# A change to a kernel

A Trainium2 kernel in Tile. Each change is traced through the code before it is run; then its result is given, and at the end why.

## The inputs

From the reference program:

~~~python
D_MODEL = 2048
BATCH = 1
SEQ = 512
DEPTH = 1
MIX_WIDTH = D_MODEL
GROUP_WIDTH = MIX_WIDTH // 2
ML_HEADS = 4
ML_HEAD_DIM = GROUP_WIDTH // ML_HEADS
RET_HEADS = 4
RET_HEAD_DIM = GROUP_WIDTH // RET_HEADS
SB_HEADS = 16
SB_HEAD_DIM = D_MODEL // SB_HEADS
CHUNK = 128
Q_BLOCK = 128
CONV_WIDTH = 4
FFN_HIDDEN = -(-8 * D_MODEL // (3 * 256)) * 256
IN0_WIDTH = 8 * GROUP_WIDTH + 2 * ML_HEADS
ROPE_BASE = 10000.0
EPS = 1e-6
kernel_name = "hybrid_mlstm_retention_stickbreaking_block"
_drawn_inputs = setup_inputs
def setup_inputs(seed: int = 0) -> dict:
    key = jax.random.key(seed)
    ks = jax.random.split(key, 24)
    f32 = jnp.float32
    dense = lambda k, fi, fo: jax.random.normal(k, (fi, fo), f32) * (fi ** -0.5)
    gain = lambda k, n: 1.0 + 0.02 * jax.random.normal(k, (n,), f32)
    b_gates0 = jnp.concatenate([
        0.1 * jax.random.normal(ks[3], (ML_HEADS,), f32),
        jnp.linspace(3.0, 6.0, ML_HEADS, dtype=f32) + 0.1 * jax.random.normal(ks[4], (ML_HEADS,), f32),
    ])
    return {
        "x": jax.random.normal(ks[0], (BATCH, SEQ, D_MODEL), f32),
        "norm_mix0": gain(ks[1], D_MODEL),
        "w_in0": dense(ks[2], D_MODEL, IN0_WIDTH),
        "b_gates0": b_gates0,
        "w_conv0": jax.random.normal(ks[5], (CONV_WIDTH, 2 * GROUP_WIDTH), f32) * (CONV_WIDTH ** -0.5),
        "g_ml0": gain(ks[6], GROUP_WIDTH),
        "g_ret0": gain(ks[7], GROUP_WIDTH),
        "w_out0": dense(ks[8], MIX_WIDTH, D_MODEL),
        "norm_ffn0": gain(ks[9], D_MODEL),
        "w_gu0": dense(ks[10], D_MODEL, 2 * FFN_HIDDEN),
        "w_down0": dense(ks[11], FFN_HIDDEN, D_MODEL),
        "norm_mix1": gain(ks[12], D_MODEL),
        "w_qkv1": dense(ks[13], D_MODEL, 3 * D_MODEL),
        "w_out1": dense(ks[14], D_MODEL, D_MODEL),
        "norm_ffn1": gain(ks[15], D_MODEL),
        "w_gu1": dense(ks[16], D_MODEL, 2 * FFN_HIDDEN),
        "w_down1": dense(ks[17], FFN_HIDDEN, D_MODEL),
        "final_norm": gain(ks[18], D_MODEL),
    }
def setup_inputs(seed=0):
    import zlib
    import numpy as np
    out = dict(_drawn_inputs(seed))
    spreads = {}
    factors = {'g_ml0': 7.412, 'g_ret0': 7.071, 'norm_ffn0': 4.227, 'final_norm': 2.843}
    for name, (base, spread) in spreads.items():
        noise = np.random.default_rng([zlib.crc32(name.encode()), seed]).standard_normal(out[name].shape)
        drawn = base * np.exp(spread * noise) if base else spread * noise
        out[name] = __import__('jax').numpy.asarray(drawn.astype(out[name].dtype))
    for name, factor in factors.items():
        out[name] = (out[name] * factor).astype(out[name].dtype)
    return out
~~~

## The kernel

This version passes the check below. Parts that the changes do not touch are left out, as marked.

~~~python
from contextlib import ExitStack
import numpy as np
import concourse.bacc as bacc
import concourse.bass as bass
import concourse.tile as tile
from concourse import mybir
from concourse._compat import with_exitstack
from concourse.bass_utils import run_bass_kernel_spmd
from concourse.masks import make_identity
F32 = mybir.dt.float32
F32R = mybir.dt.float32r
AF = mybir.ActivationFunctionType
ALU = mybir.AluOpType
P = 128
D = 2048
T = 512
KT = D // P
GW = 1024
NH = 4
HD = 256
CH = 128
NC = T // CH
CONV = 4
WOFF = (0, 512, 896, 1152, 1280)
FF = 5632
FT = FF // P
EPS = 1e-6
MASKED = 1.0e30
# ... lines 29 to 35 stand in the diff
    wp = ctx.enter_context(tc.tile_pool(name="wp", bufs=3))
    dram = ctx.enter_context(tc.tile_pool(name="dram", bufs=1, space=bass.MemoryType.DRAM))
    rp = ctx.enter_context(tc.tile_pool(name="rp", bufs=10, side="right"))
    accs = []
    ident = const.tile([P, P], F32, name="ident")
# ... lines 41 to 47 stand in the diff
    nc.scalar.copy(warm, mhalf)
    def r4(shape, dtype=F32):
        return rp.tile(shape, dtype, name="r4")
    pairs = []
    def res(m):
        return pairs[m % 8][:, m // 8, :]
    def weight(src):
        raw = wp.tile([P, WU], F32, name="raw")
        nc.sync.dma_start(out=raw, in_=src)
        return split(raw)
    def split(raw, hi=None, lo=None):
        if hi is None:
            hi, lo = wp.tile([P, WU], F32R, name="whi"), wp.tile([P, WU], F32R, name="wlo")
        nc.scalar.copy(hi, raw)
        nc.vector.tensor_tensor(out=lo, in0=raw, in1=hi.bitcast(F32), op=ALU.subtract)
        return hi, lo
    def mm3(acc, wh, wl, xh, xl, first, last):
        nc.tensor.matmul(acc, wh, xh, start=first, stop=False)
        nc.tensor.matmul(acc, wh, xl, start=False, stop=False)
        nc.tensor.matmul(acc, wl, xh, start=False, stop=last)
    def halves(pool, t, bufs):
        hi = pool.tile([P, T], F32R, name="hi", bufs=bufs)
        lo = pool.tile([P, T], F32R, name="lo", bufs=bufs)
        nc.scalar.copy(hi, t)
# ... lines 72 to 78 stand in the diff
            for i, sq in enumerate(squares):
                nc.tensor.matmul(col[:, c:c + 1], sq[:, c * P:(c + 1) * P], ones[:, 0:1], start=(c + i == 0),
                                 stop=(c == n - 1 and i == len(squares) - 1), skip_group_check=True)
        rs = const.tile([P, n], F32, name="rs")
        nc.vector.tensor_scalar(out=rs, in0=col, scalar1=1.0 / D, scalar2=EPS, op0=ALU.mult, op1=ALU.add)
        nc.gpsimd.tensor_tensor(out=rs, in0=rs, in1=mhalf[:, 0:n], op=ALU.pow)
        diag = work([P, n, P])
        for c in range(n):
            nc.vector.tensor_scalar_mul(diag[:, c, :], ident, rs[:, c:c + 1])
        row = psp.tile([P, n * P], F32, name="aux", bufs=aux_bufs)
        nc.tensor.matmul(row, ones, diag.rearrange("p c n -> p (c n)"), start=True, stop=True)
        if not copy:
            return row, rs
        rb = const.tile([P, n * P], F32, name="rb")
        nc.scalar.copy(rb, row)
# ... lines 94 to 101 stand in the diff
            for n in range(2):
                acc = acc_tile()
                for k in range(4):
                    mm3(acc, wh[:, n, k, :], wl[:, n, k, :], parts[k][0], parts[k][1], k == 0, k == 3)
                r = res(q + 8 * n)
# ... lines 107 to 115 stand in the diff
            nc.vector.tensor_tensor(out=out[:, :, 1, :], in0=src, in1=out[:, :, 0, :].bitcast(F32), op=ALU.subtract)
        def sums(q):
            a21, a11, a22, a12 = (ts[q][:, i, :] for i in range(4))
            s = r4([P, 4, HT])
            s1, s2, s3, s4 = (s[:, i, :] for i in range(4))
            nc.vector.tensor_sub(s1, a21, a22)
# ... lines 122 to 155 stand in the diff
                ks = slice(k * P, (k + 1) * P)
                last = k == KT // 2 - 1
                small = (acc[:, 0, :], wl[:, ks], cbs[k][:, c, 0, :])
                if last:
                    nc.tensor.matmul(*small, start=False, stop=False, skip_group_check=not first)
                nc.tensor.matmul(acc, wh[:, ks], cbs[k][:, c, :, :], start=(first and k == 0), stop=last,
                                 skip_group_check=not first)
                if not last:
                    nc.tensor.matmul(*small, start=False, stop=False, skip_group_check=not first)
        def block(i, s, raw):
            nc.sync.dma_start(out=raw, in_=src[i, s])
            return raw
        def added(x, y):
# ... lines 169 to 174 stand in the diff
        b22 = block(1, 1, r4([P, WU]))
        a, b, c = (psp.tile([P, 2, HT], F32, name=n) for n in ("a", "b", "c"))
        one = ep.tile([P, 2, 2, HT], F32, name="e4")
        two = ep.tile([P, 2, 2, HT], F32, name="e4")
        wa, wb = split(b11), split(b21)
        last = KT // 2 - 1 if j == 0 else KT // 2
        product(a, wa, A11, True, range(last))
        product(b, wb, A12, True, range(last))
        product(a, wa, A11, True, range(last, KT // 2))
        nc.scalar.copy(one[:, 1], a)
        product(b, wb, A12, True, range(last, KT // 2))
        yield
        nc.vector.tensor_add(one[:, 1], one[:, 1], b)
        q1 = added(b11, b12)
        t2 = added(q1, b22)
        product(a, split(t2), S2, False)
        nc.scalar.copy(two[:, 1], a)
        t4 = added(t2, b21)
        product(c, split(q1), S1, True)
        nc.scalar.copy(two[:, 0], c)
        t3 = added(b12, b22)
        if between is not None:
            between()
        product(a, split(t3), S3, False)
        nc.vector.tensor_sub(two[:, 0], two[:, 0], a)
        product(c, split(b22), S4, False)
# ... lines 201 to 229 stand in the diff
            rv = raw.rearrange("p (k c) -> p k c", c=P)
            ks = slice(s * KT // 2, (s + 1) * KT // 2)
            for i in range(2):
                nc.gpsimd.tensor_copy(rv[:, :, 32 * i:32 * i + NH], gw[:, ks, i * NH:(i + 1) * NH])
            both = ep.tile([P, KT // 2, P], F32R, name="e4")
            nc.scalar.copy(both, rv)
# ... lines 236 to 274 stand in the diff
                nc.sync.dma_start(out=pd[n, :, e, :].rearrange("p (h t) -> p h t", h=2), in_=t)
            def done(one, two):
                x, y = one[:, :, 0, :], two[:, :, 0, :]
                if kind in (4, 5):
                    cos, sin = by_half(cst[:, 0, :]), by_half(cst[:, 1, :])
# ... lines 280 to 287 left out
                elif kind not in (2, 6):
                    for t in (x, y):
                        nc.vector.tensor_mul(t, t, norm[0])
                        if kind in (3, 7):
                            nc.scalar.activation(t, t, AF.Sigmoid if kind == 3 else AF.Silu)
# ... lines 293 to 375 stand in the diff
            vt = load(n)
            v = hp.tile([P, NC, HD + 1], F32, name="v", bufs=2)
            nc.gpsimd.memset(v[:, :, HD:HD + 1], 1.0)
            for e in range(2):
                tp = psh.tile([P, T], F32, name="tp", bufs=2)
                for i in range(NC):
                    nc.tensor.transpose(out=tp[:, i * CH:(i + 1) * CH], in_=vt[:, e, i * CH:(i + 1) * CH], identity=ident)
                for i in range(NC):
                    nc.scalar.activation(v[:, i, e * P:(e + 1) * P], tp[:, i * CH:(i + 1) * CH], AF.Copy,
# ... lines 385 to 391 stand in the diff
        def conv_silu(n, n0, name):
            x = load(n)
            z = hp.tile([P, 2, T], F32, name="z4", bufs=2)
            for e in range(2):
                wk = lambda j: wc[:, j, n0 + e:n0 + e + 1]
                nc.scalar.activation(z[:, e, :], x[:, e, :], AF.Copy, scale=wk(3))
                for j in (2, 1, 0):
                    sh = 3 - j
                    nc.vector.scalar_tensor_tensor(out=z[:, e, sh:], in0=x[:, e, 0:T - sh], scalar=wk(j),
# ... lines 401 to 408 stand in the diff
                for e in range(2):
# ... lines 410 to 417 stand in the diff
                take(j, num)
        def finish(h, hn, g0, gate, pool):
            parts = []
            for e in range(2):
                tp = psh.tile([P, T], F32, name="tp", bufs=2)
                for i in range(NC):
                    nc.tensor.transpose(out=tp[:, i * CH:(i + 1) * CH], in_=hn[:, i, e * P:(e + 1) * P], identity=ident)
                y = hp.tile([P, T], F32, name="y", tag="z", bufs=2)
                g = g0 + 2 * h + e
                nc.vector.scalar_tensor_tensor(out=y, in0=tp, scalar=gv[:, g:g + 1], in1=gate[:, e, :],
# ... lines 428 to 445 stand in the diff
                    if j < NC - 1:
                        nxt = hp.tile([P, 1], F32, name="bias", bufs=4)
# ... lines 448 to 471 stand in the diff
            ga = load(28 + h)
            dec = hp.tile([P, NC * CH], F32, name="dec", tag="dm", bufs=2)
# ... lines 474 to 515 stand in the diff
        norm = []
        def hidden(j):
            def done(gate, up):
# ... lines 519 to 574 stand in the diff
            total = ep.tile([P, 2, HT], F32, name="e4")
            def after(q):
                r = pairs[q][:, :, ts]
                sq = total if q == 0 else ep.tile([P, 2, HT], F32, name="e4")
                nc.scalar.activation(sq, r, AF.Square)
# ... lines 580 to 587 left out
                    acc = psd.tile([P, 2, HT], F32, name="mm", bufs=4)
# ... lines 589 to 599 left out
            row, _ = rms(lambda shape: ep.tile(shape, F32, name="e4"), psd, [total[:, n, :] for n in range(2)], 2, False)
# ... lines 601 to 615 left out
    mask = np.where(diff >= 0, 0.0, MASKED).astype(f)
    return dict(cs=cs, mask=mask, decay=dec.astype(f))
def _lay_out(i):
    c = np.ascontiguousarray
    def k_major(w):
        k, n = w.shape
        return w.reshape(k // P, P, n // P, P)
    def grouped(w):
# ... lines 624 to 631 stand in the diff
    return dict(
        xT=c(np.asarray(i["x"])[0].T),
        w_in=tiles.reshape(32, 2, 2, P, WU),
# ... lines 635 to 641 stand in the diff
    )
def kernel(**inputs):
    arrays = {**_lay_out(inputs), **_tables()}
    nc = bacc.Bacc("TRN2", target_bir_lowering=False, num_devices=1)
    args = {n: nc.dram_tensor(f"in_{n}", a.shape, mybir.dt.from_np(a.dtype), kind="ExternalInput").ap()
# ... lines 647 to 649 left out
        trunk(tc, outT=outT, **args)
    r = run_bass_kernel_spmd(nc, [{f"in_{n}": a for n, a in arrays.items()}], core_ids=[0])
    return np.ascontiguousarray(r.results[0]["outT"].T)[None]
~~~

## The check

Each version is built for the chip and then run in the instruction-level simulator with its race detector on. The run must end, and the outputs must be finite and agree with the reference within bounds. A version can fail by a data race, a semaphore race, a deadlock, NaN or inf, wrong values, a read of memory that it has not written, or a refusal by the build. The simulator fills memory that was never written with NaN and refuses most reads of bytes that still belong to an earlier tile. Tile gives a tile its slot at its first write; tiles of one tag take their slots in the order in which the code first writes them, while other ready work may be reordered; a deadlock over slots is found when the kernel is built.

## Change 1, to the kernel above

~~~diff
--- before.py
+++ after.py
@@ -29,7 +29,7 @@
 WU = 1024
 HT = T // 2
 @with_exitstack
-def trunk(ctx: ExitStack, tc: tile.TileContext, xT, w_in, w_gate, w_out, w_gu, w_down,
+def trunk(ctx: ExitStack, tc: tile.TileContext, xT, w_in, w_gate, w_out, w_gu, w_down, w_pairs,
           vec, b_gates, w_conv, cs, mask, decay, outT):
     nc = tc.nc
     const = ctx.enter_context(tc.tile_pool(name="const", bufs=1))
@@ -41,7 +41,8 @@
     make_identity(nc, ident)
     ones = const.tile([P, P], F32, name="ones")
     nc.vector.memset(ones, 1.0)
-    mhalf = const.tile([P, NC], F32, name="mhalf")
+    small = const.tile([P, 2 * NC], F32, name="small")
+    mhalf, bg = small[:, 0:NC], small[0:36, NC:NC + 1]
     nc.vector.memset(mhalf, -0.5)
     gv = const.tile([P, 64], F32, name="gv")
     warm = const.tile([P, NC], F32, name="warm")
@@ -72,7 +73,7 @@
         nc.vector.tensor_tensor(out=lo, in0=t, in1=hi.bitcast(F32), op=ALU.subtract)
         return hi, lo
     def acc_tile():
-        return accs[-1].tile([P, T], F32, name="mm", bufs=4)
+        return accs[-1].tile([P, T], F32, name="mm", bufs=3 if len(accs) == 1 else 4)
     def rms(work, psp, squares, n=NC, copy=True, aux_bufs=1):
         col = psp.tile([P, n], F32, name="aux", bufs=aux_bufs)
         for c in range(n):
@@ -94,8 +95,8 @@
         return rb, rs
     def repeated(row, n):
         return bass.AP(row.tensor, row.offset, [row.ap[0], [0, n], [1, T]])
-    def residual_gemm(src, parts, after=None):
-        for q in range(KT // 2):
+    def residual_gemm(src, parts, after=None, steps=range(KT // 2)):
+        for q in steps:
             wh, wl = weight(src[q])
             wh = wh.rearrange("p (n k c) -> p n k c", n=2, k=4)
             wl = wl.rearrange("p (n k c) -> p n k c", n=2, k=4)
@@ -107,9 +108,9 @@
                 nc.vector.tensor_add(r, r, acc)
             if after is not None:
                 after(q)
-    A11, A22, A12, S1, S2, S3, S4 = range(7)
-    def combinations(pool, g0, take, vector_scale=False):
-        total = const.tile([P, T], F32, name="total", tag="rb")
+    S1, S2, S3, S4, A11, A22, A12 = range(7)
+    def combinations(pool, g0, take, lag=1, first=A11):
+        total = None if g0 is None else const.tile([P, T], F32, name="total", tag="rb")
         cbs, ts = [], []
         def two(out, src):
             nc.scalar.copy(out[:, :, 0, :], src)
@@ -122,34 +123,36 @@
             nc.vector.tensor_sub(s2, s1, a11)
             nc.vector.tensor_sub(s3, a11, a21)
             nc.vector.tensor_add(s4, a12, s2)
-            two(cbs[q][:, 3:7], s)
+            two(cbs[q][:, 0:4], s)
         def combine(q, x):
-            t = r4([P, 4, HT])
-            for n in range(2):
+            t = x.rearrange("p n (h t) -> p (n h) t", h=2) if g0 is None else r4([P, 4, HT])
+            for n in range(0 if g0 is None else 2):
                 g = gv[:, g0 + q + 8 * n:g0 + q + 8 * n + 1]
                 half = t[:, 2 * n:2 * n + 2, :].rearrange("p h t -> p (h t)")
-                if vector_scale and n == 1:
+                if lag > 1 and n == 1:
                     nc.vector.tensor_scalar_mul(half, x[:, n, :], g)
                 else:
                     nc.scalar.activation(half, x[:, n, :], AF.Copy, scale=g)
             cb = pool.tile([P, 7, 2, HT], F32R, name="cb")
-            two(cb[:, 0:3], t[:, 1:4, :])
+            two(cb[:, first:7], t[:, first - 3:4, :])
             cbs.append(cb)
             ts.append(t)
-            take(q, t, two)
-            if q > 0:
-                sums(q - 1)
-            sq = r4([P, 2, T])
-            nc.scalar.activation(sq, x, AF.Square)
-            if q == 0:
-                nc.gpsimd.tensor_tensor(out=total, in0=sq[:, 0, :], in1=sq[:, 1, :], op=ALU.add)
-            else:
-                for n in range(2):
-                    nc.gpsimd.tensor_tensor(out=total, in0=total, in1=sq[:, n, :], op=ALU.add)
+            take(q)
+            if q >= lag:
+                sums(q - lag)
+            if g0 is not None:
+                sq = r4([P, 2, T])
+                nc.scalar.activation(sq, x, AF.Square)
+                if q == 0:
+                    nc.gpsimd.tensor_tensor(out=total, in0=sq[:, 0, :], in1=sq[:, 1, :], op=ALU.add)
+                else:
+                    for n in range(2):
+                        nc.gpsimd.tensor_tensor(out=total, in0=total, in1=sq[:, n, :], op=ALU.add)
             if q == KT // 2 - 1:
-                sums(q)
+                for late in range(q + 1 - lag, q + 1):
+                    sums(late)
         return total, cbs, combine
-    def strassen(j, src, cbs, ep, psp, done, between=None):
+    def strassen(j, src, cbs, ep, psp, done, between=None, ahead=None):
         def product(acc, w, c, first, ks=range(KT // 2)):
             wh, wl = w
             for k in ks:
@@ -169,6 +172,8 @@
             t = r4([P, WU])
             nc.vector.tensor_add(t, x, y)
             return t
+        if ahead is not None:
+            ahead()
         b11 = block(0, 0, wp.tile([P, WU], F32, name="raw"))
         b21 = block(0, 1, r4([P, WU]) if j == 1 else wp.tile([P, WU], F32, name="raw"))
         b12 = block(1, 0, r4([P, WU]))
@@ -201,29 +206,36 @@
         nc.vector.tensor_sub(two[:, 1], c, two[:, 1])
         product(a, split(t4), A22, False)
         nc.scalar.copy(one[:, 0], a)
+        yield
         for x in (two, one):
             nc.vector.tensor_add(x[:, :, 0, :], x[:, :, 0, :], x[:, :, 1, :])
         done(one, two)
     def all_pairs(pairs_of_tiles, cbs, ep, psp, between):
-        steps = [strassen(j, src, cbs, ep, psp, done, between if j == 0 else None)
-                 for j, (src, done) in enumerate(pairs_of_tiles)]
+        steps = [strassen(j, src, cbs, ep, psp, done, between.get(j), *ahead)
+                 for j, (src, done, *ahead) in enumerate(pairs_of_tiles)]
         for step in steps[:2]:
             next(step)
-        for step in steps:
-            for _ in step:
-                pass
+        for j, step in enumerate(steps):
+            if j > 1:
+                next(step)
+            if j > 0:
+                next(steps[j - 1], None)
+            next(step)
+        next(step, None)
     def by_half(row):
         return bass.AP(row.tensor, row.offset, [row.ap[0], [HT, 2], [1, HT]])
     xq = xT.rearrange("(n q p) t -> q p n t", n=2, p=P)
     pd = dram.tile([32, P, 2, T], F32, name="pd")
-    gd = dram.tile([36, T], F32, name="gd")
+    rows = dram.tile([2, NH, T], F32, name="rows")
     with ExitStack() as proj:
         cbp = proj.enter_context(tc.tile_pool(name="cb0", bufs=KT // 2))
         ep = proj.enter_context(tc.tile_pool(name="ep0", bufs=4, side="right"))
         psp = proj.enter_context(tc.tile_pool(name="ps0", bufs=2, space=bass.MemoryType.PSUM))
-        gacc = [psp.tile([P, 2, HT], F32, name="aux") for _ in range(2)]
+        order = [24, 25, 26, 27, 16, 0, 4, 20, 8, 1, 5, 17, 2, 9, 6, 21, 3, 10, 18, 7, 28, 11, 22, 29, 30, 19, 31, 12, 23, 13, 14, 15]
+        gacc = psp.tile([P, T], F32, name="aux")
         gw = const.tile([P, KT, 2 * NH], F32, name="gw")
         bv = []
+        cols = []
         def gate_weight(s):
             raw = ep.tile([P, WU], F32, name="e4")
             nc.gpsimd.memset(raw, 0.0)
@@ -236,39 +248,98 @@
             nc.vector.tensor_tensor(out=both[:, :, 64:100], in0=rv[:, :, 0:36], in1=both[:, :, 0:36].bitcast(F32),
                                     op=ALU.subtract)
             bv.append(both)
-        def gate_products(q, t, two):
-            a21 = r4([P, 1, 2, HT], F32R)
-            two(a21, t[:, 0:1, :])
-            cb = cbs[q]
-            for s, xs in enumerate(((a21[:, 0], cb[:, A11]), (cb[:, A22], cb[:, A12]))):
-                for acc, x in zip(gacc, xs):
-                    nc.tensor.matmul(acc, bv[s][:, q, :], x, start=(q + s == 0), stop=(q == KT // 2 - 1 and s == 1))
-        total, cbs, combine = combinations(cbp, 0, gate_products, True)
+        plain = order[0:2]
+        pacc = [psp.tile([P, T], F32, name=n) for n in ("c", "c", "a", "b")]
+        wq = []
+        def products(q):
+            if q == 0:
+                for s in range(2):
+                    gate_weight(s)
+            wh, wl = (w.rearrange("p (n s c) -> p n s c", s=2, c=P) for w in wq[q])
+            for s in range(2):
+                xh, xl = (cbs[q][:, S4 + 2 * s:S4 + 2 * s + 2, i, :] for i in range(2))
+                first, last = q + s == 0, q == KT // 2 - 1 and s == 1
+                for n, acc in enumerate(pacc):
+                    mm3(acc, wh[:, n, s, :], wl[:, n, s, :], xh, xl, first, last)
+                for x in (xh, xl):
+                    nc.tensor.matmul(gacc, bv[s][:, q, :], x, start=first and x is xh, stop=last and x is xl)
+        total, cbs, combine = combinations(cbp, 0, products, 2, S4)
+        nc.sync.dma_start(out=gv, in_=vec)
         for q in range(KT // 2):
             x = r4([P, 2, T])
             nc.sync.dma_start(out=x, in_=xq[q])
+            raw = wp.tile([P, WU], F32, name="raw")
+            nc.sync.dma_start(out=raw.rearrange("p (n c) -> p n c", c=P),
+                              in_=w_in[plain[0]:plain[1] + 1, :, :, :, q * P:(q + 1) * P]
+                              .rearrange("n i s p c -> p (n i s) c"))
             if q == 0:
-                nc.sync.dma_start(out=gv, in_=vec)
                 nc.sync.dma_start(out=gw, in_=w_gate)
-                for s in range(2):
-                    gate_weight(s)
+            wq.append(split(raw))
             combine(q, x)
-        gsum = ep.tile([36, 2, 2, HT], F32, name="e4")
-        for acc, g in zip(gacc, (gsum[:, 0], gsum[:, 1])):
-            nc.scalar.copy(g, acc[64:100])
-            nc.vector.tensor_add(g, g, acc[0:36])
-        nc.vector.tensor_add(gsum[:, :, 0, :], gsum[:, :, 0, :], gsum[:, :, 1, :])
+        plain_out = [[ep.tile([P, 2, 2, HT], F32, name="e4") for _ in range(2)] for _ in plain]
+        for n, acc in enumerate(pacc):
+            nc.scalar.copy(plain_out[n // 2][n % 2][:, :, 0, :], acc.rearrange("p (h t) -> p h t", h=2))
+        gsum = r4([P, T])[0:36]
+        nc.scalar.copy(gsum, gacc[64:100])
+        nc.vector.tensor_add(gsum, gsum, gacc[0:36])
         cst = r4([P, 2, T])
         nc.sync.dma_start(out=cst, in_=cs)
+        nc.sync.dma_start(out=bg[0:NH, :], in_=b_gates[0:NH, :])
+        nc.sync.dma_start(out=bg[32:32 + NH, :], in_=b_gates[NH:2 * NH, :])
         norm = []
         def normalise():
             rb, rs = rms(r4, psp, [total], aux_bufs=2)
             norm.extend((by_half(rb), rs))
             for e in range(2):
                 nc.vector.tensor_mul(cst[:, e, :], cst[:, e, :], rb)
-            g = gsum[:, :, 0, :]
-            nc.vector.tensor_mul(g, g, by_half(rb[0:36, :]))
-            nc.sync.dma_start(out=gd.rearrange("p (h t) -> p h t", h=2), in_=g)
+            nc.vector.tensor_mul(gsum, gsum, rb[0:36, :])
+        def gates():
+            space = [r4([36, 2, T]) for _ in range(3)]
+            st = space[0][:, 0, :]
+            e, u, lg, d, f = (x[0:NH, n, :] for x, n in ((space[0], 1), (space[1], 0), (space[1], 1),
+                                                         (space[2], 0), (space[2], 1)))
+            fr, ig = gsum, gsum[0:NH, :]
+            nc.vector.tensor_scalar(out=ig, in0=ig, scalar1=bg[0:NH, :], scalar2=None, op0=ALU.add)
+            nc.vector.tensor_scalar(out=fr[32:32 + NH, :], in0=fr[32:32 + NH, :], scalar1=bg[32:32 + NH, :],
+                                    scalar2=None, op0=ALU.add)
+            nc.scalar.copy(f, fr[32:32 + NH, :])
+            nc.scalar.activation(e, f, AF.Abs)
+            nc.scalar.activation(e, e, AF.Exp, scale=-1.0)
+            nc.vector.tensor_scalar_add(u, e, 1.0)
+            nc.scalar.activation(lg, u, AF.Ln)
+            nc.vector.scalar_tensor_tensor(out=d, in0=u, scalar=-1.0, in1=e, op0=ALU.add, op1=ALU.subtract)
+            nc.vector.reciprocal(u, u)
+            nc.vector.tensor_mul(d, d, u)
+            nc.vector.tensor_sub(lg, lg, d)
+            lf = e
+            nc.vector.scalar_tensor_tensor(out=lf, in0=f, scalar=0.0, in1=lg, op0=ALU.min, op1=ALU.subtract)
+            b, c, m = f, u, lg
+            carry = const.tile([NH, NC + 1], F32, name="carry", tag="warm")
+            nc.vector.memset(carry, 0.0)
+            nc.gpsimd.memset(st, 0.0)
+            for i in range(NC):
+                s = slice(i * CH, (i + 1) * CH)
+                last = slice((i + 1) * CH - 1, (i + 1) * CH)
+                nc.vector.tensor_tensor_scan(out=b[:, s], data0=ones[0:NH, :], data1=lf[:, s], initial=0.0,
+                                             op0=ALU.mult, op1=ALU.add)
+                nc.vector.tensor_sub(c[:, s], ig[:, s], b[:, s])
+                nc.vector.tensor_tensor_scan(out=m[:, s], data0=c[:, s], data1=c[:, s],
+                                             initial=carry[:, i:i + 1], op0=ALU.max, op1=ALU.max)
+                nc.vector.tensor_add(carry[:, i + 1:i + 2], b[:, last], m[:, last])
+            nc.vector.tensor_copy(st[0:NH, :], c)
+            bm = d
+            nc.vector.tensor_add(bm, b, m)
+            nc.scalar.activation(st[32:32 + NH, :], bm, AF.Exp, scale=-1.0)
+            nc.sync.dma_start(out=rows[0], in_=m)
+            nc.sync.dma_start(out=rows[1], in_=b)
+            tp = psp.tile([P, T], F32, name="aux")
+            for i in range(NC):
+                nc.tensor.transpose(out=tp[:, i * P:i * P + 36], in_=st[:, i * CH:(i + 1) * CH],
+                                    identity=ident[0:36, 0:36])
+            cols.append(const.tile([P, NC, 2, NH], F32, name="cols", tag="gw"))
+            tv = tp.rearrange("p (i c) -> p i c", i=NC)
+            for n in range(2):
+                nc.vector.tensor_copy(cols[0][:, :, n, :], tv[:, :, 32 * n:32 * n + NH])
         def stored(n):
             kind = n // 4
             def store(e, t):
@@ -293,83 +364,25 @@
                 store(0, x)
                 store(1, y)
             return done
-        order = [24, 25, 16, 20, 26, 17, 21, 27, 18, 22, 8, 19, 23, 9, 10, 11, 0, 4, 1, 5, 2, 6, 3, 7,
-                 28, 29, 30, 31, 12, 13, 14, 15]
-        all_pairs([(w_in[n], stored(n)) for n in order], cbs, ep, psp, normalise)
-    rs = norm[1]
+        for n, out in zip(plain, plain_out):
+            stored(n)(*out)
+        all_pairs([(w_in[n], stored(n)) for n in order[2:]], cbs, ep, psp, {0: normalise})
+        gates()
+    rs, cols = norm[1], cols[0]
     held = ExitStack()
     yp = held.enter_context(tc.tile_pool(name="yp", bufs=4, side="right", reuse_waits="tile"))
     psh = held.enter_context(tc.tile_pool(name="psh", bufs=1, space=bass.MemoryType.PSUM, reuse_waits="tile"))
     accs.append(psh)
     with ExitStack() as mix:
         hp = mix.enter_context(tc.tile_pool(name="hp", bufs=1, reuse_waits="tile"))
-        bg = hp.tile([36, 1], F32, name="bg", bufs=1)
-        mask_sb = hp.tile([P, CH], F32, name="mask_sb", bufs=1)
-        wc = hp.tile([P, CONV, KT], F32, name="wc", bufs=1)
-        def load_constants():
-            nc.sync.dma_start(out=mask_sb, in_=mask)
-            nc.sync.dma_start(out=wc, in_=w_conv)
-            nc.sync.dma_start(out=bg[0:NH, :], in_=b_gates[0:NH, :])
-            nc.sync.dma_start(out=bg[32:32 + NH, :], in_=b_gates[NH:2 * NH, :])
-        rows = dram.tile([2, NH, T], F32, name="rows")
-        cols = hp.tile([P, NC, 36], F32, name="cols", bufs=1)
-        def gates():
-            row = lambda name: hp.tile([NH, T], F32, name=name, tag="gr", bufs=7)
-            fr = hp.tile([36, T], F32, name="fr", tag="gr", bufs=7)
-            nc.sync.dma_start(out=fr, in_=gd)
-            ig = row("g0")
-            nc.vector.tensor_scalar(out=ig, in0=fr[0:NH, :], scalar1=bg[0:NH, :], scalar2=None, op0=ALU.add)
-            nc.vector.tensor_scalar(out=fr[32:32 + NH, :], in0=fr[32:32 + NH, :], scalar1=bg[32:32 + NH, :],
-                                    scalar2=None, op0=ALU.add)
-            f = row("g2")
-            nc.scalar.copy(f, fr[32:32 + NH, :])
-            e = row("g3")
-            nc.scalar.activation(e, f, AF.Abs)
-            nc.scalar.activation(e, e, AF.Exp, scale=-1.0)
-            u = row("g4")
-            nc.vector.tensor_scalar_add(u, e, 1.0)
-            lg = row("g5")
-            nc.scalar.activation(lg, u, AF.Ln)
-            d = hp.tile([NH, T], F32, name="d", tag="gr", bufs=7)
-            nc.vector.scalar_tensor_tensor(out=d, in0=u, scalar=-1.0, in1=e, op0=ALU.add, op1=ALU.subtract)
-            nc.vector.reciprocal(u, u)
-            nc.vector.tensor_mul(d, d, u)
-            nc.vector.tensor_sub(lg, lg, d)
-            lf = row("g3")
-            nc.vector.scalar_tensor_tensor(out=lf, in0=f, scalar=0.0, in1=lg, op0=ALU.min, op1=ALU.subtract)
-            b = row("g2")
-            c = row("g4")
-            m = row("g5")
-            one = row("g1")
-            nc.vector.memset(one, 1.0)
-            carry = hp.tile([NH, NC + 1], F32, name="carry", bufs=1)
-            nc.vector.memset(carry, 0.0)
-            st = hp.tile([36, T], F32, name="st", tag="bc", bufs=2)
-            nc.gpsimd.memset(st, 0.0)
-            for i in range(NC):
-                s = slice(i * CH, (i + 1) * CH)
-                last = slice((i + 1) * CH - 1, (i + 1) * CH)
-                nc.vector.tensor_tensor_scan(out=b[:, s], data0=one[:, s], data1=lf[:, s], initial=0.0,
-                                             op0=ALU.mult, op1=ALU.add)
-                nc.vector.tensor_sub(c[:, s], ig[:, s], b[:, s])
-                nc.vector.tensor_tensor_scan(out=m[:, s], data0=c[:, s], data1=c[:, s],
-                                             initial=carry[:, i:i + 1], op0=ALU.max, op1=ALU.max)
-                nc.vector.tensor_add(carry[:, i + 1:i + 2], b[:, last], m[:, last])
-            nc.vector.tensor_copy(st[0:NH, :], c)
-            bm = row("g3")
-            nc.vector.tensor_add(bm, b, m)
-            nc.scalar.activation(st[32:32 + NH, :], bm, AF.Exp, scale=-1.0)
-            nc.gpsimd.dma_start(out=rows[0], in_=m)
-            nc.gpsimd.dma_start(out=rows[1], in_=b)
-            return st
-        def gate_columns(st):
-            tp = psh.tile([P, T], F32, name="aux", bufs=1)
-            for i in range(NC):
-                nc.tensor.transpose(out=tp[:, i * P:i * P + 36], in_=st[:, i * CH:(i + 1) * CH],
-                                    identity=ident[0:36, 0:36])
-            nc.vector.tensor_copy(cols, tp.rearrange("p (i c) -> p i c", i=NC)[:, :, 0:36])
-        def load(n, name="ld", bufs=4):
-            t = hp.tile([P, 2, T], F32, name=name, bufs=bufs)
+        ahead = {}
+        for n in (20, 16, 24):
+            ahead[n] = r4([P, 2, T])
+            nc.sync.dma_start(out=ahead[n], in_=pd[n])
+        def load(n):
+            if n in ahead:
+                return ahead[n]
+            t = hp.tile([P, 2, T], F32, name="ld", bufs=4)
             nc.sync.dma_start(out=t, in_=pd[n])
             return t
         def values(n):
@@ -385,7 +398,7 @@
                                          scale=rs[:, i:i + 1])
             return v
         def two_parts(t, name):
-            hi, lo = (hp.tile([P, 2, T], F32R, name=name + x, bufs=1) for x in "hl")
+            hi, lo = (hp.tile([P, 2, T], F32R, name=name + x, bufs=2) for x in "hl")
             nc.scalar.copy(hi, t)
             nc.vector.tensor_tensor(out=lo, in0=t, in1=hi.bitcast(F32), op=ALU.subtract)
             return hi, lo
@@ -401,8 +414,8 @@
                                                    in1=z[:, e, sh:], op0=ALU.mult, op1=ALU.add)
             nc.scalar.activation(z, z, AF.Silu)
             return two_parts(z, name)
-        def core(qT, kT, v, weigh, take, width):
-            w = hp.tile([P, WOFF[NC]], F32, name="w", bufs=1)
+        def scores(qT, kT, weigh):
+            w = hp.tile([P, WOFF[NC]], F32, name="w", bufs=2)
             for i in range(NC):
                 ks, l0 = slice(i * CH, (i + 1) * CH), min(i, NC - 2) * CH
                 sc = psh.tile([P, T], F32, name="tp", bufs=2)
@@ -410,8 +423,10 @@
                     mm3(sc[:, l0:T], kT[0][:, e, ks], kT[1][:, e, ks], qT[0][:, e, l0:T], qT[1][:, e, l0:T],
                         e == 0, e == 1)
                 weigh(i, w[:, WOFF[i]:WOFF[i + 1]], sc[:, i * CH:T])
+            return w
+        def sums(w, v, take, width):
             for j in range(NC):
-                num = psh.tile([P, T], F32, name="num", bufs=1)
+                num = psh.tile([P, T], F32, name="num", bufs=2)
                 for i in range(j + 1):
                     o = WOFF[i] + (j - i) * CH
                     nc.tensor.matmul(num[:, 0:width], w[:, o:o + CH], v[:, i, 0:width], start=(i == 0), stop=(i == j))
@@ -428,18 +443,18 @@
                                                op0=ALU.mult, op1=ALU.mult)
                 parts.append(halves(pool, y, 4))
             return parts
-        def mlstm_head(h, pool):
+        def mlstm_head(h, pool, out):
             kT = conv_silu(4 + h, 8 + 2 * h, "kT")
             qT = conv_silu(h, 2 * h, "qT")
             v = values(8 + h)
             ga = load(12 + h)
-            bc = hp.tile([P, 2, T], F32, name="bc", bufs=2)
+            bc = hp.tile([P, 2, T], F32, name="bc", bufs=1)
             nc.sync.dma_start(out=bc, in_=rows[:, h, :].partition_broadcast(P))
             dm = hp.tile([P, NC, CH], F32, name="dm", bufs=2)
             mb = bass.AP(mask_sb.tensor, mask_sb.offset, [mask_sb.ap[0], [0, NC], mask_sb.ap[1]])
             nc.vector.tensor_tensor(out=dm, in0=bc[:, 0, :].rearrange("p (i l) -> p i l", i=NC), in1=mb, op=ALU.add)
             def weigh(i, w, sc):
-                bias = cols[:, i, h:h + 1]
+                bias = cols[:, i, 0, h:h + 1]
                 for j in range(i, NC):
                     src = dm[:, i, :] if j == i else bc[:, 0, j * CH:(j + 1) * CH]
                     nc.scalar.activation(w[:, (j - i) * CH:(j - i + 1) * CH], src, AF.Exp, scale=-1.0, bias=bias)
@@ -448,24 +463,27 @@
                         nc.vector.tensor_add(nxt, bias, bc[:, 1, (j + 1) * CH - 1:(j + 1) * CH])
                         bias = nxt
                 nc.vector.scalar_tensor_tensor(out=w, in0=sc, scalar=HD ** -0.5, in1=w, op0=ALU.mult, op1=ALU.mult)
+            w = scores(qT, kT, weigh)
+            yield
             hn = hp.tile([P, NC, HD], F32, name="hn", bufs=2)
             rd = hp.tile([P, NC], F32, name="rd", bufs=2)
             ss = hp.tile([P, NC], F32, name="ss", bufs=2)
             def take(i, num):
                 r = rd[:, i:i + 1]
                 nc.scalar.activation(r, num[:, HD:HD + 1], AF.Abs)
-                nc.vector.tensor_max(r, r, cols[:, i, 32 + h:33 + h])
+                nc.vector.tensor_max(r, r, cols[:, i, 1, h:h + 1])
                 nc.vector.reciprocal(r, r)
                 nc.vector.tensor_scalar_mul(hn[:, i, :], num[:, 0:HD], r)
                 junk = hp.tile([P, HD], F32, name="junk", tag="z", bufs=2)
                 nc.scalar.activation(junk, hn[:, i, :], AF.Square, accum_out=ss[:, i:i + 1])
-            core(qT, kT, v, weigh, take, HD + 1)
+            sums(w, v, take, HD + 1)
             nc.vector.tensor_scalar(out=ss, in0=ss, scalar1=1.0 / HD, scalar2=EPS, op0=ALU.mult, op1=ALU.add)
             nc.gpsimd.tensor_tensor(out=ss, in0=ss, in1=mhalf, op=ALU.pow)
             for i in range(NC):
                 nc.vector.tensor_scalar_mul(hn[:, i, :], hn[:, i, :], ss[:, i:i + 1])
-            return finish(h, hn, 48, ga, pool)
-        def retention_head(h, pool):
+            yield
+            out.extend(finish(h, hn, 48, ga, pool))
+        def retention_head(h, pool, out):
             kT = two_parts(load(20 + h), "kT")
             qT = two_parts(load(16 + h), "qT")
             v = values(24 + h)
@@ -474,42 +492,61 @@
             nc.sync.dma_start(out=dec, in_=decay[h])
             def weigh(i, w, sc):
                 nc.vector.tensor_mul(w, sc, dec[:, 0:(NC - i) * CH])
+            w = scores(qT, kT, weigh)
+            yield
             hn = hp.tile([P, NC, HD], F32, name="hn", bufs=2)
             mv = hp.tile([P, NC, 2], F32, name="mv", bufs=2)
-            rr = hp.tile([P, NC], F32, name="rr", bufs=2)
+            rr, shift = (hp.tile([P, NC], F32, name=n, bufs=2) for n in ("rr", "shift"))
             def take(i, num):
                 bs = hp.tile([P, 6], F32, name="bs", bufs=2)
                 nc.vector.bn_stats(out=bs, in_=num[:, 0:HD])
-                nc.vector.tensor_copy(hn[:, i, :], num[:, 0:HD])
+                nc.scalar.copy(hn[:, i, :], num[:, 0:HD])
                 nc.vector.bn_aggr(out=mv[:, i, :], in_=bs)
-            core(qT, kT, v, weigh, take, HD)
+            sums(w, v, take, HD)
             nc.vector.tensor_scalar_add(rr, mv[:, :, 1], EPS)
             nc.gpsimd.tensor_tensor(out=rr, in0=rr, in1=mhalf, op=ALU.pow)
+            nc.vector.scalar_tensor_tensor(out=shift, in0=mv[:, :, 0], scalar=-1.0, in1=rr, op0=ALU.mult, op1=ALU.mult)
             for i in range(NC):
-                nc.vector.tensor_scalar(out=hn[:, i, :], in0=hn[:, i, :], scalar1=mv[:, i, 0:1], scalar2=rr[:, i:i + 1],
-                                        op0=ALU.subtract, op1=ALU.mult)
-            return finish(h, hn, 56, ga, pool)
-        first = [retention_head(h, hp) for h in (0, 1)]
-        load_constants()
-        for q in range(KT // 2):
-            pairs.append(r4([P, 2, T]))
-            nc.sync.dma_start(out=pairs[q], in_=xq[q])
-        st = gates()
-        second = [retention_head(h, yp) for h in (2, 3)]
-        residual_gemm(w_out[2], first[0] + first[1])
-        gate_columns(st)
-        third = [mlstm_head(h, hp) for h in (0, 1)]
-        residual_gemm(w_out[3], second[0] + second[1])
-        fourth = [mlstm_head(h, yp) for h in (2, 3)]
-        residual_gemm(w_out[0], third[0] + third[1])
+                nc.scalar.activation(hn[:, i, :], hn[:, i, :], AF.Identity, scale=rr[:, i:i + 1],
+                                     bias=shift[:, i:i + 1])
+            yield
+            out.extend(finish(h, hn, 56, ga, pool))
+        mask_sb = hp.tile([P, CH], F32, name="mask_sb", bufs=1)
+        wc = hp.tile([P, CONV, KT], F32, name="wc", bufs=1)
+        parts = [[] for _ in range(4)]
+        heads = [retention_head(h, (hp, yp)[h // 2], parts[h // 2]) for h in range(NH)]
+        heads += [mlstm_head(h, (hp, yp)[h // 2], parts[2 + h // 2]) for h in range(NH)]
+        def go(h):
+            if h < len(heads):
+                next(heads[h], None)
+        def load_residual():
+            nc.sync.dma_start(out=mask_sb, in_=mask)
+            nc.sync.dma_start(out=wc, in_=w_conv)
+            for q in range(KT // 2):
+                pairs.append(r4([P, 2, T]))
+                nc.sync.dma_start(out=pairs[q], in_=xq[q])
+        fill = iter([(n, q) for n in range(3) for q in range(KT // 2)])
+        FILL = (0, 0, 2, 3, 3, 5, 3, 4, 4)
+        go(0)
+        for h in range(len(heads) + 1):
+            go(h + 1)
+            if h > 0:
+                go(h - 1)
+            go(h)
+            if h == 1:
+                load_residual()
+            for _ in range(FILL[h]):
+                n, q = next(fill)
+                residual_gemm(w_out[(2, 3, 0)[n]], parts[n], steps=[q])
+        fourth = parts[3]
     resd = dram.tile([KT // 2, P, 2, T], F32, name="resd")
     hd = dram.tile([FT, P, T], F32, name="hd")
     with ExitStack() as gu:
         cbp = gu.enter_context(tc.tile_pool(name="cb1", bufs=KT // 2, reuse_waits="tile"))
-        def spill(q, t, two):
+        def spill(q):
             nc.sync.dma_start(out=resd[q], in_=pairs[q])
         total, cbs, combine = combinations(cbp, 16, spill)
-        residual_gemm(w_out[1], fourth[0] + fourth[1], after=lambda q: combine(q, pairs[q]))
+        residual_gemm(w_out[1], fourth, after=lambda q: combine(q, pairs[q]))
         held.close()
         ep = gu.enter_context(tc.tile_pool(name="ep1", bufs=4, side="right", reuse_waits="tile"))
         psf = gu.enter_context(tc.tile_pool(name="psf", bufs=2, space=bass.MemoryType.PSUM, reuse_waits="tile"))
@@ -519,56 +556,72 @@
                 gate, up = gate[:, :, 0, :], up[:, :, 0, :]
                 nc.vector.tensor_mul(gate, gate, by_half(norm[0]))
                 nc.scalar.activation(gate, gate, AF.Silu)
+                nc.vector.tensor_mul(up, up, by_half(norm[0]))
                 nc.vector.tensor_mul(up, up, gate)
                 nc.sync.dma_start(out=hd[j].rearrange("p (h t) -> p h t", h=2), in_=up)
             return done
         all_pairs([(w_gu[j], hidden(j)) for j in range(FT)], cbs, ep, psf,
-                  lambda: norm.extend(rms(r4, psf, [total])))
-        parts = []
-        for i in range(0, 4, 2):
-            raw, hi, lo = r4([P, 2, T]), r4([P, 2, T], F32R), r4([P, 2, T], F32R)
-            nc.sync.dma_start(out=raw, in_=hd[i:i + 2].rearrange("j p t -> p j t"))
-            nc.vector.tensor_mul(raw, raw, repeated(norm[0], 2))
-            nc.scalar.copy(hi, raw)
-            nc.vector.tensor_tensor(out=lo, in0=raw, in1=hi.bitcast(F32), op=ALU.subtract)
-            parts += [(hi[:, e, :], lo[:, e, :]) for e in range(2)]
+                  {0: lambda: norm.extend(rms(r4, psf, [total]))})
+        yd = [dram.tile([KT // 2, P, 2, T], F32, name="yd%d" % i) for i in range(4)]
+        def plainly(g, out):
+            parts = []
+            for i in range(4 * g, 4 * g + 4, 2):
+                raw, hi, lo = r4([P, 2, T]), r4([P, 2, T], F32R), r4([P, 2, T], F32R)
+                nc.sync.dma_start(out=raw, in_=hd[i:i + 2].rearrange("j p t -> p j t"))
+                nc.scalar.copy(hi, raw)
+                nc.vector.tensor_tensor(out=lo, in0=raw, in1=hi.bitcast(F32), op=ALU.subtract)
+                parts += [(hi[:, e, :], lo[:, e, :]) for e in range(2)]
+            _, cbs, combine = combinations(cbp, None, lambda q: None)
+            for q in range(KT // 2):
+                x = r4([P, 2, T])
+                nc.sync.dma_start(out=x, in_=hd[4 * g + 4 + q:4 * g + 13 + q:8].rearrange("j p t -> p j t"))
+                wh, wl = (w.rearrange("p (n k c) -> p n k c", n=2, k=4) for w in weight(w_down[g][q]))
+                y = ep.tile([P, 2, T], F32, name="e4")
+                for n in range(2):
+                    acc = psf.tile([P, T], F32, name="abc"[(2 * q + n) % 3])
+                    for k in range(4):
+                        mm3(acc, wh[:, n, k, :], wl[:, n, k, :], parts[k][0], parts[k][1], k == 0, k == 3)
+                    nc.scalar.copy(y[:, n, :], acc)
+                nc.sync.dma_start(out=out[q], in_=y)
+                combine(q, x)
+            return cbs
+        def added_up(q, a, b, out):
+            r = []
+            def ahead():
+                for src in (a, b):
+                    r.append(r4([P, 2, T]))
+                    nc.sync.dma_start(out=r[-1], in_=src[q])
+            def done(one, two):
+                for x in r:
+                    for n, t in enumerate((one[:, :, 0, :], two[:, :, 0, :])):
+                        nc.vector.tensor_add(t, t, x[:, n, :].rearrange("p (h t) -> p h t", h=2))
+                for n, t in enumerate((one[:, :, 0, :], two[:, :, 0, :])):
+                    nc.sync.dma_start(out=out[q][:, n, :].rearrange("p (h t) -> p h t", h=2), in_=t)
+            return done, ahead
+        for i, (a, b) in enumerate(((resd, yd[0]), (yd[1], yd[2]))):
+            cbs = plainly(5 * i, yd[2 * i])
+            all_pairs([(w_pairs[i, q], *added_up(q, a, b, yd[2 * i + 1])) for q in range(KT // 2)], cbs, ep, psf, {})
     with ExitStack() as down:
         dp = down.enter_context(tc.tile_pool(name="dp", bufs=2, reuse_waits="tile"))
         ep = down.enter_context(tc.tile_pool(name="ep2", bufs=4, side="right", reuse_waits="tile"))
         psd = down.enter_context(tc.tile_pool(name="psd", bufs=1, space=bass.MemoryType.PSUM, reuse_waits="tile"))
-        accs.append(psd)
+        raw = dp.tile([P, 4, T], F32, name="hr", bufs=1)
+        parts = dp.tile([P, 4, 2, 2, HT], F32R, name="hs", bufs=1)
+        nc.sync.dma_start(out=raw, in_=hd[FT - 4:FT].rearrange("j p t -> p j t"))
+        src, hi, lo = raw.rearrange("p j (x t) -> p j x t", x=2), parts[:, :, :, 0, :], parts[:, :, :, 1, :]
+        nc.scalar.copy(hi, src)
+        nc.vector.tensor_tensor(out=lo, in0=src, in1=hi.bitcast(F32), op=ALU.subtract)
+        kept = []
         for q in range(KT // 2):
-            pairs[q] = dp.tile([P, 2, T], F32, name="res", bufs=8)
-            nc.sync.dma_start(out=pairs[q], in_=resd[q])
-        def group(g):
-            raw = dp.tile([P, 4, T], F32, name="hr")
-            both = dp.tile([P, 4, 2, T], F32R, name="hs")
-            nc.sync.dma_start(out=raw, in_=hd[4 * g:4 * g + 4].rearrange("j p t -> p j t"))
-            nc.vector.tensor_mul(raw, raw, repeated(norm[0], 4))
-            if g < FT // 4 - 1:
-                src, hi, lo = raw, both[:, :, 0, :], both[:, :, 1, :]
-            else:
-                both = both.rearrange("p j x (h t) -> p j x h t", h=2)
-                src, hi, lo = raw.rearrange("p j (x t) -> p j x t", x=2), both[:, :, :, 0, :], both[:, :, :, 1, :]
-            nc.scalar.copy(hi, src)
-            nc.vector.tensor_tensor(out=lo, in0=src, in1=hi.bitcast(F32), op=ALU.subtract)
-            return [(hi[:, e], lo[:, e]) for e in range(4)] if g < FT // 4 - 1 else both
-        kept = []
-        def keep(q):
             raw = wp.tile([P, WU], F32, name="raw")
             nc.sync.dma_start(out=raw, in_=w_down[FT // 4 - 1][q])
+            pairs[q] = dp.tile([P, 2, T], F32, name="res", bufs=8)
+            nc.sync.dma_start(out=pairs[q], in_=yd[3][q])
             if q < 5:
                 hi, lo = r4([P, WU], F32R), r4([P, WU], F32R)
             else:
                 hi, lo = (dp.tile([P, WU], F32R, name="kept", bufs=6) for _ in range(2))
             kept.append(split(raw, hi, lo))
-        for g in range(FT // 4 - 1):
-            nxt = group(g + 1)
-            if g == FT // 4 - 2:
-                for q in range(KT // 2):
-                    keep(q)
-            residual_gemm(w_down[g], parts)
-            parts = nxt
         ov = outT.rearrange("(n q p) t -> q p n t", n=2, p=P)
         for hf in range(2):
             ts = slice(hf * HT, (hf + 1) * HT)
@@ -624,8 +677,12 @@
         k, n = w.shape
         v = w.reshape(k // 512, 4, P, 2, n // 256, P)
         return c(v.transpose(0, 4, 2, 3, 1, 5)).reshape(k // 512, n // 256, P, WU)
+    def paired(w):
+        v = w.reshape(2, 8, P, 2, 8, P)
+        return c(v.transpose(4, 3, 0, 2, 1, 5)).reshape(8, 2, 2, P, WU)
     w_in = np.asarray(i["w_in0"])
     w_gu = np.asarray(i["w_gu0"])
+    w_down = np.asarray(i["w_down0"])
     tiles = c(k_major(w_in[:, :8 * GW]).reshape(2, 8, P, 64, P).transpose(3, 0, 2, 1, 4)).reshape(64, 2, P, WU)
     gu = k_major(w_gu).reshape(2, 8, P, 2, FT, P)
     vec = np.concatenate([np.asarray(i[n]).reshape(-1, P) for n in ("norm_mix0", "norm_ffn0", "final_norm", "g_ml0", "g_ret0")])
@@ -635,7 +692,8 @@
         w_gate=c(w_in[:, 8 * GW:].reshape(KT, P, 2 * NH).transpose(1, 0, 2)),
         w_out=grouped(np.asarray(i["w_out0"])),
         w_gu=c(gu.transpose(4, 3, 0, 2, 1, 5)).reshape(FT, 2, 2, P, WU),
-        w_down=grouped(np.asarray(i["w_down0"])),
+        w_down=grouped(w_down),
+        w_pairs=np.stack([paired(w_down[k * P:(k + 16) * P]) for k in (4, 24)]),
         vec=c(vec.T),
         b_gates=c(np.asarray(i["b_gates0"]).reshape(2 * NH, 1)),
         w_conv=c(np.asarray(i["w_conv0"]).reshape(CONV, KT, P).transpose(2, 0, 1)),
~~~

### Trace

1. The diff in order.
- `w_pairs` becomes an argument. `small` holds `mhalf` and `bg`. `mm` takes 3 PSUM slots. `residual_gemm` gains `steps`.
- The combination indices are renumbered, and `combinations` gains `lag`, `first` and a `g0=None` form.
- `strassen` gains `ahead()` before its blocks and a second `yield`. `all_pairs` is re-sequenced.
- The projection computes columns 24 and 25 plainly in `pacc`. `gsum` moves from `ep` to `r4`. `gates()` moves in, using `r4` and the const tags `warm` and `gw`.
- Heads become generators driven by `go` and `FILL`; `w`, `num`, `kT*` and `qT*` take 2 buffers.
- `hidden` normalises `up`. `plainly` and `added_up` replace most of the down GEMM, with DRAM tiles `yd0` to `yd3`; the host adds `paired`.

2. Do the new indices address the right data? `first=S4=3` writes `cb[:, 3:7]` from `t[:, 0:4]`, so 3=a21, 4=A11, 5=A22, 6=A12. `products` takes `S4 + 2*s`, slices 3:5 and 5:7, which are both token halves of row block s. `sums` later overwrites 0:4, slice 3 included, after the reads at `take(q)`; Tile orders that write after those reads. With lag 2, q=2 does `sums(0)`, and q=7 does `sums(5)`, then 6 and 7. All eight are covered.

3. Plain weights: `w_in[24:26, ..., q*P:(q+1)*P]` gives [P,8,128], 1024 columns into `raw`; `wq` is viewed as n=4, s=2. Four accumulators in tags c, c, a, b plus `gacc` in aux use 5 of 8 banks. `order` lists 32 distinct numbers, and kind 6 needs no norm when stored early.

4. SBUF in the projection is close to full. const: 512+512+32+256+32+2048+32+512 = 3936 bytes. wp 36864, cb 8 x 14336 = 114688, ep 16384, r4 40960. The sum is 212832 against about 208 KiB, the usable figure the Trainium skill's SBUF page gives. It fits, because `bg` shares `small` and `carry` shares `warm`.

5. SBUF in the mix phase: ld 16384, v 8256, z4 8192, z 4096, kT and qT parts 32768, w 10240, bc 4096, dm 4096, hn 8192, hi and lo 16384, mask and wc 768, small ones 512, giving 113984. With const 3936, wp 36864, r4 40960 and yp 16384 the total is 212128, which fits. PSUM there is tp 2, num 2, mm 3.

6. `gates()`: is a value overwritten too early? `lf = e` is written after `d` read `e`; `b = f` after `lf` read `f`; `c = u` after the last `d*u`; `m = lg` after `lf`. The `st` memset covers all 36 rows before the transposes. `bg` rows 0:4 and 32:36 are loaded, and only those are read. Closed.

7. Head schedule: `FILL` sums to 24. n=0 runs at h=2 to 4, after `go(1)` finishes head 1 at h=2. n=1 starts at h=5, after head 3 finishes at h=4. n=2 runs at h=7 and 8, after head 5 finishes at h=6. The hp hi/lo slots are rewritten by head 4 at h=5, after n=0 ended at h=4. The `ahead` tiles end in the first part of head 0, so the eight `pairs` fit in ten r4 slots.

8. Now r4 over the first `all_pairs`. `rp` has `bufs=10`, and each r4 here is one 4 KiB slot. Held: `cst`, `gsum`. `for step in steps[:2]: next(step)` writes b12, b22 for j=0, then b21, b12, b22 for j=1: 7 held. Step 0 resumes with q1, t2, t4: exactly 10. By t3, q1 has been released by `split(q1)`. `diag` in `normalise` finds room. It closes with nothing spare.

9. In the gate-up `all_pairs` nothing long-lived is held, so the peak, counted in code order, is 5 + 3 = 8. `plainly` holds four hi/lo tiles plus passing x and s; those four end with its GEMMs. `yd` order: yd1 = resd + yd0 + product, yd3 = yd1 + yd2 + product. K blocks 0-3, 4-19, 20-23, 24-39, 40-43 cover all 44, and `paired` matches the block layout.

10. The same count for the `w_pairs` call, which passes `ahead`. Each step runs `r.append(r4([P, 2, T]))` twice and fills both by DMA before its blocks. Those two tiles are read only in `done`, after the second `yield`. First trip:
- `next(steps[0])`: r, r, b12, b22 makes 4 held; b11 and b21 are in wp.
- `next(steps[1])`: r, r, then b21 (`r4([P, WU]) if j == 1`), b12, b22 makes 9 held.
- The loop with j=0 resumes step 0: `q1 = added(b11, b12)` makes 10 held.
- `t2 = added(q1, b22)` needs an eleventh slot.

11. Can any of the ten be released before t2 is written?
- q1 is an operand of t2, and later of `split(q1)`.
- Step 0's b12 waits for `t3 = added(b12, b22)`, after t2 in this tag's order; its b22 is read by t2, t3 and `split(b22)`.
- Step 0's two r tiles wait for `done`, which adds into `one` and `two`; `two` receives products of `split(t2)`.
- Step 1's b21, b12, b22 are needed by its q1, t2, t4, t3, and those tiles are first written after step 0's t2.
- Step 1's r tiles wait for its own `done`.
Reordering other ready work does not help, since first writes of one tag keep code order. Every holder depends on t2 or on a later r4 tile, so the cycle is closed.

12. Could the earlier phases have left extra room, or could `ahead` be deferred? The pool is fixed at ten, `r4` passes no `bufs` of its own, and `ahead()` stands before `b11 = block(...)`. The count assumes no leftover holder, so ten is the most favourable case.

13. Weighing: the dense spots of steps 4, 5 and 8 fit; no race or wrong index was found. The r4 demand of eleven at t2, twelve at t4, is certain on every schedule, and a slot cycle is found while the kernel is built. The forecast is a deadlock over the r4 slots in the first `w_pairs` pass.

Verdict before the run: it deadlocks (chance of passing: 4 in 100).

### Result

The version deadlocked.

~~~text
DeadlockException: Deadlock detected!
Tile r4_16663 (needed by I-16664, InstTensorTensor from kernel.py::173) is waiting for a slot of tag 'r4' (without tag= or offset=, a tile's tag is its name) of pool 'rp' (bufs=10); all of that tag's slots are held by r4_16544, r4_16546, r4_16552, r4_16554, r4_16602, r4_16604, r4_16608, r4_16610, r4_16612, r4_16661.
Tile raw_16902 (needed by I-16903, InstDMACopy from kernel.py::169) is waiting for a slot of tag 'raw' (without tag= or offset=, a tile's tag is its name) of pool 'wp' (bufs=3); all of that tag's slots are held by raw_16550, raw_16606, raw_16900.
If the tiles on a line above must be live at the same time, raise bufs= for their tag or give some of them another tag.
  line 707, in kernel: with tile.TileContext(nc) as tc:
~~~

## Trying a fix

Steps 10 and 11 found it: the held tiles are `r4_16544` to `r4_16612`, nine in all, and `r4_16661`, which is `q1`; `r4_16663` is `t2`. The `raw_16902` wait follows from it. The repair must start the `ahead` tiles after `t2`, `t4` and `t3`, yet before `done`.

~~~diff
--- before.py
+++ after.py
@@ -173,6 +173,4 @@
             nc.vector.tensor_add(t, x, y)
             return t
-        if ahead is not None:
-            ahead()
         b11 = block(0, 0, wp.tile([P, WU], F32, name="raw"))
         b21 = block(0, 1, r4([P, WU]) if j == 1 else wp.tile([P, WU], F32, name="raw"))
@@ -199,4 +197,6 @@
         nc.scalar.copy(two[:, 0], c)
         t3 = added(b12, b22)
+        if ahead is not None:
+            ahead()
         if between is not None:
             between()
~~~

At step 0's `t4` the r4 count is five blocks plus `q1`, `t2` and `t4`, so eight. After `t3` it is four blocks, `t3`, `t4` and two loaded tiles, again eight of ten. Later steps hold fewer, since each `done` precedes the next step's second part. No space is added. The remaining risk is a fault in the last phases that the build had not yet reached; their indices and slot counts seem consistent. Chance of passing: 87 in 100.

The patched version passed the check.

The patched version passed, so the simulator's values agreed too; it was not run on a chip. The patch cures the fault: slots now suffice in order. It keeps `ahead()` before `done` and gives up loading both tiles before the blocks. "must start the `ahead` tiles after `t2`, `t4` and `t3`" is false: called right after the first `yield`, step 0 would count five blocks, two tiles, q1, t2 and t4, ten in all, and `t3` could take the slot that `split(q1)` frees.

## Why change 1 failed

Tiles of one tag are first written in code order, and a tile keeps its slot until its last use; this comes from the check's rules and the message. If every holder's last use depends on the waiting tile or a later one of its tag, no order frees a slot. Before the change `strassen` filled no r4 tiles for `done` to read, so, counted in code order, two started steps held at most eight r4 slots of their own.

On a chip. The build stops while the instructions are being ordered, so no program exists and nothing reaches a chip.

The trace in hindsight. The forecast was right. Steps 10 and 11 decided it, and they hold: nine held after both starts, ten with q1, t2 refused.

Step 13 is false in one part: r4 demand of "twelve at t4, is certain on every schedule". Only the eleventh at t2 is certain; `split(q1)` does not depend on t4 and may run earlier, freeing q1 (not run).

The byte sums recount to 212832 and 212128. At 32 bytes a slot, separate tiles for `bg` and `carry` would add 64 bytes.

The failing build bears out that the tiles of step 8 fit, since every earlier r4 tile got its slot before t2. The patched version's pass bears out that the spaces suffice, and the indices and the values of the steps before, as far as this check reaches. No second fault showed.

To carry over. When a software-pipelined step gains tiles filled early and read only at its end, count that tag's live slots across all steps started together, at each first write in code order. Take a slot as free only where its tile's last use needs neither the tile being written nor a later one of the tag.
